# A change to a kernel

A Trainium2 kernel in raw Bass. Each change is traced through the code before it is run; then its result is given, and at the end why.

## The inputs

From the reference program:

~~~python
D_MODEL = 1024
BATCH = 1
SEQ = 256
DEPTH = 1
GRID_W = 64
CTX_LEN = 256
HEAD_DIM = 64
ATTN_HEADS = 8
ATTN_KV_HEADS = 2
GQA_GROUP = ATTN_HEADS // ATTN_KV_HEADS
RET_HEADS = 8
ATTN_WIDTH = ATTN_HEADS * HEAD_DIM
KV_WIDTH = ATTN_KV_HEADS * HEAD_DIM
RET_WIDTH = RET_HEADS * HEAD_DIM
MIX_WIDTH = ATTN_WIDTH + RET_WIDTH
IN_PROJ_WIDTH = ATTN_WIDTH + 2 * KV_WIDTH + 4 * RET_WIDTH
SPLITS = (ATTN_WIDTH, ATTN_WIDTH + KV_WIDTH, ATTN_WIDTH + 2 * KV_WIDTH,
          ATTN_WIDTH + 2 * KV_WIDTH + RET_WIDTH, ATTN_WIDTH + 2 * KV_WIDTH + 2 * RET_WIDTH,
          ATTN_WIDTH + 2 * KV_WIDTH + 3 * RET_WIDTH)
FFN_HIDDEN = -(-8 * D_MODEL // (3 * 256)) * 256
N_MOD = 6
QBLOCK = 128
RET_CHUNK = 128
ROPE_BASE = 10000.0
ATTN_SCALE = HEAD_DIM ** -0.5
EPS = 1e-6
D_MIX = D_MODEL
HGRN_W = D_MIX // 2
CONV_W = D_MIX - HGRN_W
HGRN_HEADS = 4
HGRN_DV = HGRN_W // HGRN_HEADS
HGRN_DK = 128
HGRN_F = HGRN_HEADS * HGRN_DK
CONV_GROUPS = 8
CONV_K = 3
CHUNK = 64
def setup_inputs(seed=0):
    out = dict(first_inputs(seed))
    for name, value in second_inputs(seed + 1).items():
        if name != "x":
            out[name + "_2"] = value
    return out
def setup_inputs(seed=0):
    import zlib
    import numpy as np
    out = dict(_drawn_inputs(seed))
    spreads = {}
    factors = {'g_post_mix': 2.733,
     'g_post_ffn': 2.841,
     'q_norm_g': 8.0,
     'k_norm_g': 8.0,
     'ffn1_norm_2': 5.902,
     'mix_norm_2': 2.919,
     'lb_param_2': 8.0,
     'hgrn_out_norm_2': 8.0,
     'xattn_norm_2': 8.0,
     'mem_norm_2': 8.0,
     'ffn2_norm_2': 24.046,
     'final_norm_2': 8.085}
    for name, (base, spread) in spreads.items():
        noise = np.random.default_rng([zlib.crc32(name.encode()), seed]).standard_normal(out[name].shape)
        drawn = base * np.exp(spread * noise) if base else spread * noise
        out[name] = __import__('jax').numpy.asarray(drawn.astype(out[name].dtype))
    for name, factor in factors.items():
        out[name] = (out[name] * factor).astype(out[name].dtype)
    return out
~~~

## The kernel

This version passes the check below. Parts that the changes do not touch are left out, as marked.

~~~python
from contextlib import ExitStack
import numpy as np
import concourse.bass as bass
from concourse import mybir
F32 = mybir.dt.float32
F32R = mybir.dt.float32r
I32 = mybir.dt.int32
ALU = mybir.AluOpType
ACT = mybir.ActivationFunctionType
AX = mybir.AxisListType
P = 128
T = 256
TB = T // P
D = 1024
KC = D // P
HD = 64
HEADS = 8
KV_HEADS = 2
GROUP = HEADS // KV_HEADS
PAIRS = HEADS // 2
FFN = 2816
UP = FFN // 256
# ... lines 23 to 27 left out
RING = 3
LEVELS = 7
W_KV = 0
W_IN = W_KV + 8
W_OUT = W_IN + 11
W_UP = [W_OUT + 4, 0, 0]
W_DN = [W_UP[0] + 2 * UP, 0, 0]
# ... lines 35 to 43 left out
N_MOD = 24
MOD_A = 8
STREAM = [("w", W_KV)]
# ... lines 47 to 53 stand in the diff
    for _ in range(IN_MODS[_j]):
        STREAM.append(("mod", _m))
        _m += 1
# ... lines 57 to 63 stand in the diff
_at = 0
for _name, _n in [("g_pre_mix", 8), ("g_post_mix", 8), ("g_pre_ffn", 8), ("g_post_ffn", 8), ("b_mod", 48),
                  ("ffn1_norm", 8), ("mix_norm", 8), ("xattn_norm", 8), ("mem_norm", 8), ("ffn2_norm", 8),
# ... lines 67 to 77 left out
def shape_constants():
    i = np.arange(P, dtype=np.float32)
    ident = np.eye(P, dtype=np.float32)
# ... lines 81 to 91 left out
    cos, sin = np.cos(ang), np.sin(ang)
    tiles = lambda a: a.reshape(TB, P, HD).transpose(1, 0, 2).reshape(P, TB * HD)
# ... lines 94 to 96 left out
    src, dst = np.arange(P)[:, None], np.arange(P)[None, :]
# ... lines 98 to 107 left out
class BankPlan:
# ... lines 109 to 112 left out
    def streamed(self, name, bank):
        self.of[name] = (bank, self.fills[bank], None)
        self.fills[bank] += 1
    def signalled(self, name, bank):
        self.of[name] = (bank, self.fills[bank], self.signals[bank])
        self.fills[bank] += 1
        self.signals[bank] += 1
FIRST_T = [(stage, 2 * half + e) for half in range(2) for stage in ("xT", "ctxT") for e in range(2)]
def plan_banks():
    plan = BankPlan()
    def transposes(stage, n):
        for q in range(n):
            plan.signalled((stage, q), 5 + q % 2)
# ... lines 126 to 134 left out
        for tb in range(TB):
# ... lines 136 to 139 left out
        for tb in range(TB):
            plan.streamed(("kv", c, tb), (c % 2) * 2 + tb)
    plan.streamed("mod_a", 7)
    transposes("keyT", 4)
# ... lines 144 to 150 stand in the diff
    plan.signalled("states", 4)
# ... lines 152 to 170 stand in the diff
    for q in range(4):
        plan.signalled(("gain_row", q), 4 + q % 2)
    for q in range(2):
# ... lines 174 to 179 left out
    for part, banks in [("zf", [0, 1]), ("zq", [2, 3]), ("zi", [0, 1]), ("zc", [2, 3]), ("zu", [0, 1]),
                        ("zb", [2, 3]), ("zg", [0, 1])]:
        for tb, bank in enumerate(banks):
# ... lines 183 to 203 left out
        for tb in range(TB):
# ... lines 205 to 207 left out
        for tb in range(TB):
# ... lines 209 to 211 left out
        for tb in range(TB):
            plan.signalled(("mscores", h, tb), [4, 7][tb])
        plan.signalled(("mprobsT", h), 5 + h % 2)
    for half in range(2):
        for tb in range(TB):
# ... lines 217 to 219 left out
        for tb in range(TB):
# ... lines 221 to 224 left out
def two_blocks_kernel(nc, io):
    plan = plan_banks()
# ... lines 227 to 229 left out
    def sem(name):
        if name not in named:
            named[name] = sems.enter_context(nc.semaphore(name))
        return named[name]
    with sems, stack:
# ... lines 235 to 240 left out
        hT_hi = sb("hT_hi", [P, KC, T], F32R)
        hT_lo = sb("hT_lo", [P, KC, T], F32R)
# ... lines 243 to 258 left out
        ident = fixed[:, 0:P]
# ... lines 260 to 286 left out
        qaT, kaT = carve(0, PAIRS, T), carve(1024, KV_HEADS, 4 * P)
        qrT = carve(2048, PAIRS, T)
        krT = xn[:].rearrange("p b d -> p (b d)").rearrange("p (h t) -> p h t", t=T)
        acc_a = carve(0, 2, 2, 512)
        const1 = carve(at, N_CONST1); at += N_CONST1
        vr = carve(at, 4, 512); ctx_in = carve(at, TB, D); at += 2048
# ... lines 293 to 298 stand in the diff
        qan = carve(at, TB, 512); at += 1024
# ... lines 300 to 305 stand in the diff
        state = shifted_T[:].rearrange("p a (h c) -> p a h c", c=HD)
        ctx_decay = sb("ctx_decay", [P, 4, HEADS])
        lg_rows = sb("lg_rows", [P, 16])
        lg_pairs = sb("lg_pairs", [P, 8])
# ... lines 310 to 315 left out
        def c1(name, a=0, b=None):
            lo, hi = CONST1[name]
            return const1[:, lo + a:(lo + b if b is not None else hi)]
# ... lines 319 to 341 left out
        bank = [stack.enter_context(nc.psum_tensor(f"bank{b}", [P, 512], F32)) for b in range(8)]
# ... lines 343 to 349 left out
        def free(eng, name):
            b, k, _ = plan.of[name]
            if k:
                eng.wait_ge(bank_read[b], k)
            return bank[b]
        def filled(eng, name):
            b, _, s = plan.of[name]
            eng.wait_ge(bank_full[b], s + 1)
            return bank[b]
        def read_out(eng, name):
            b, k, _ = plan.of[name]
            eng.wait_ge(bank_read[b], k + 1)
        def bank_of(name):
            return bank[plan.of[name][0]]
        def full_sem(name):
            return bank_full[plan.of[name][0]]
        def read_sem(name):
            return bank_read[plan.of[name][0]]
# ... lines 368 to 380 left out
        def product_done(eng, name, c):
# ... lines 382 to 386 left out
            unit = W_DN[name[1]] + UP - 1 if name[0] == "down" else last[name[0]] + step[name[0]] * c
# ... lines 388 to 393 left out
        def _(sp):
# ... lines 395 to 411 left out
            with sp.Fori(0, first // RING - 1) as i:
                for j in range(RING):
                    u0 = HEAD_UNITS + RING + j
                    sp.wait_ge(split_ready, i * RING + (W_OUT + j + 1))
                    sp.dma_start(raw[:, u0 % RING, :], io["weights"][bass.ds(i * RING + u0, 1)].rearrange("a p n -> (a p) n"))\
                        .then_inc(raw_ready[u0 % RING], 16)
# ... lines 418 to 422 left out
        def _(pool):
            def low_part(v_slot, u_slot, count):
                pool.wait_ge(hi_ready, count)
                pool.tensor_tensor(w_lo[:, v_slot, :], raw[:, u_slot, :], w_hi[:, v_slot, :].bitcast(F32),
                                   ALU.subtract).then_inc(split_ready, 1)
# ... lines 428 to 434 left out
        def _(act):
            chained = [0]
            def chain(ins):
                chained[0] += 1
                ins.then_inc(sem("act_chain"), 1)
                act.wait_ge(sem("act_chain"), chained[0])
            def high_part(v_slot, u_slot, loads, used, waits=True):
                act.wait_ge(raw_ready[u_slot], loads)
                if waits:
                    act.wait_ge(split_used, used)
                act.activation(w_hi[:, v_slot, :], raw[:, u_slot, :], ACT.Copy).then_inc(hi_ready, 1)
            split = [0]
            def split_to(n):
                while split[0] < min(n, N_W):
                    v = split[0]
                    u = RAW_AT[("w", v)]
                    high_part(v % RING, u % RING, 16 * (u // RING + 1), v - RING + 1, v >= RING)
                    split[0] += 1
            def split_behind(p):
# ... lines 454 to 460 stand in the diff
                act.wait_ge(split_used, v + 1)
            norms = [0]
            def norm_stats(src, ready):
# ... lines 464 to 468 left out
                act.activation(xn_junk[0], src[:, 0, :], ACT.Square, accum_out=ssq[:, 0:1]).then_inc(sem("norm_ss_a"), 1)
                act.wait_ge(sem("norm_ss_a"), n + 1)
                act.wait_ge(sem("norm_ss_v"), n + 1)
                act.activation(rms[:, :], ssq[:, :], ACT.Sqrt, scale=1.0 / D, bias=eps[:, 0:1]).then_inc(sem("norm_rms"), 1)
                act.wait_ge(sem("norm_rstd"), n + 1)
            xn_junk = [rows[:, 0, :]]
            def norm_scale(src, dst):
                act.activation(dst[:, 0, :], src[:, 0, :], ACT.Copy, scale=rstd[:, 0:1]).then_inc(sem("xn_a"), 1)
            def split_T(stage, gain=None, shifted=False, hi=hT_hi, n=4, qs=None, first=0):
                for q in qs or range(n):
                    if shifted:
                        act.wait_ge(sem("full_T"), shifts[0] + 1)
                        act.activation(hi[:, 2 * q:2 * q + 2, :], shift_buf(shifts[0]), ACT.Copy).then_inc(sem("T_hi"), 1)
# ... lines 482 to 484 left out
                    if gain is None:
                        act.activation(hi[:, first + 2 * q:first + 2 * q + 2, :].rearrange("p a t -> p (a t)"), b[:, :], ACT.Copy)\
                            .then_inc(sem("T_hi"), 1)
                    else:
                        act.activation(hi[:, 2 * q, :], b[:, 0:T], ACT.Copy, scale=gain[:, 2 * q:2 * q + 1])
                        act.activation(hi[:, 2 * q + 1, :], b[:, T:2 * T], ACT.Copy, scale=gain[:, 2 * q + 1:2 * q + 2])\
                            .then_inc(sem("T_hi"), 1)
            shifts = [0]
            def copy_out(name, dst, func=ACT.Copy, n=512, scale=1.0):
                act.activation(dst, bank_of(name)[:, 0:n], func, scale=scale).then_inc(read_sem(name), 1)
            act.wait_ge(sem("eps_set"), 1)
            act.wait_ge(sem("cols_loaded"), 16)
            act.activation(silu_c[:].rearrange("p k c -> p (k c)"), col("cond"), ACT.Silu).then_inc(sem("silu_c"), 1)
            act.activation(lg_rows[:, :], col("decay_rows"), ACT.Exp).then_inc(sem("lg_exp"), 1)
            act.activation(lg_pairs[:, :], col("decay_pairs"), ACT.Exp).then_inc(sem("lg_exp"), 1)
# ... lines 500 to 507 left out
            for c in range(4):
# ... lines 509 to 512 left out
                for tb in range(TB):
                    dst = (mem_k if c < 2 else memV)[:, tb, (c % 2) * 512:(c % 2 + 1) * 512]
# ... lines 515 to 518 left out
                if c == 2:
                    act.wait_ge(sem("lg_neg"), 2)
                    act.wait_ge(sem("const1_loaded"), 16)
                    for fb in range(2):
                        for jb in range(TB):
                            a = act.activation(ctx_decay[:, 2 * fb + jb, :], lg_rows[:, 8 * fb:8 * fb + 8], ACT.Exp,
                                               scale=c1("ctx_dist", 2 * fb + jb, 2 * fb + jb + 1))
                            a.then_inc(sem("ctx_decay"), 1)
            split_to(W_IN + 1)
            for q in range(4):
                b = filled(act, ("keyT", q))
                act.activation(memKT[:, 2 * q:2 * q + 2, :].rearrange("p a t -> p (a t)"), b[:, :], ACT.Copy)\
                    .then_inc(read_sem(("keyT", q)), 1)
            for n in range(4):
# ... lines 533 to 539 stand in the diff
                    for tile in range(4):
                        copy_out((part, tile), staged[:, tile, :])
# ... lines 542 to 544 left out
                elif part == "kava":
                    for tile in range(4):
                        copy_out((part, tile), kava[:, tile, :], n=256)
# ... lines 548 to 567 stand in the diff
                    half = slice(64 * e, 64 * e + 64)
                    ins = act.activation(krT.rearrange("p (n e) t -> p n e t", e=2)[half, 2 * q:2 * q + 2, e, :],
                                         b[half, :].rearrange("p (n t) -> p n t", t=T), ACT.Copy)
                ins.then_inc(read_sem(("krT", q)), 1)
            b = filled(act, ("kaT", 0))
            for e in range(2):
# ... lines 574 to 584 stand in the diff
                    filled(act, ("probsT", s - 2))
                act.activation(probs[:, s % 2, :], bank_of(("scores", s))[:, :], ACT.Exp, scale=HD ** -0.5,
# ... lines 587 to 616 stand in the diff
            act.wait_ge(sem("ret_var"), 1)
            act.activation(head_rms[:, :], head_ss[:, :], ACT.Sqrt, scale=1.0 / HD, bias=eps[:, 0:1])\
                .then_inc(sem("ret_rms"), 1)
            split_to(W_OUT + 4)
            for q in range(4):
                b = filled(act, ("gain_row", q))
                act.activation(rows[:, q // 2, (q % 2) * 512:(q % 2 + 1) * 512], b[:, :], ACT.Copy)\
                    .then_inc(read_sem(("gain_row", q)), 1)
# ... lines 625 to 635 left out
            def ffn(f):
                up, dn = W_UP[f], W_DN[f]
                def silu_gate(c, before):
                    act.wait_ge(split_used, before)
                    for tb in range(TB):
                        act.activation(gate[:, c % 3, tb, :], bank[(c % 3) * 2 + tb][:, 0:256], ACT.Silu,
                                       scale=rstd[:, tb:tb + 1] if f else 1.0)\
# ... lines 643 to 781 left out
        def _(dve):
            chained = [0]
            def chain(ins):
                chained[0] += 1
                ins.then_inc(sem("dve_chain"), 1)
                dve.wait_ge(sem("dve_chain"), chained[0])
# ... lines 788 to 800 left out
            hi_seen = [0]
            shifts = [0]
            shifted_names = []
            def shifted_T_parts(parts):
# ... lines 805 to 817 left out
                def low(n, name, shift, hi, lo):
                    hi_seen[0] += 1
                    dve.wait_ge(sem("T_hi"), hi_seen[0])
                    k = slice(2 * name[1], 2 * name[1] + 2)
                    dve.tensor_tensor(lo[:, k, :], shift_buf(n), hi[:, k, :].bitcast(F32), ALU.subtract)\
                        .then_inc(read_sem(name), 1)
# ... lines 824 to 829 left out
            def split_T(stage, gain=None, shift=None, hi=hT_hi, lo=hT_lo, n=4, first=0):
# ... lines 831 to 833 left out
                for q in range(n):
                    name = (stage, q)
                    hi_seen[0] += 1
                    dve.wait_ge(sem("T_hi"), hi_seen[0])
                    b = bank_of(name)
                    if gain is None:
                        k = slice(first + 2 * q, first + 2 * q + 2)
                        dve.tensor_tensor(lo[:, k, :], b[:, :].rearrange("p (a t) -> p a t", t=T),
                                          hi[:, k, :].bitcast(F32), ALU.subtract).then_inc(read_sem(name), 1)
                    else:
                        for e in range(2):
                            k = 2 * q + e
                            ins = dve.scalar_tensor_tensor(out=lo[:, k, :], in0=b[:, e * T:(e + 1) * T],
                                                           scalar=gain[:, k:k + 1], in1=hi[:, k, :].bitcast(F32),
# ... lines 848 to 857 stand in the diff
                                        ALU.mult))
                if len(dst.shape) == 4:
                    a = a.rearrange("p (k j) d -> p k j d", k=KV_HEADS)
                    b = b.rearrange("p (k j) d -> p k j d", k=KV_HEADS)
                dve.tensor_tensor(dst, a, b, ALU.add).then_inc(sem("rope_done"), 1)
                ropes[0] += 1
                dve.wait_ge(sem("rope_done"), ropes[0])
            heads = lambda ap: ap.rearrange("p (h d) -> p h d", d=HD)
# ... lines 866 to 873 left out
            dve.tensor_scalar(lg_pairs[:, :], lg_pairs[:, :], -1.0, None, ALU.mult).then_inc(sem("lg_neg"), 1)
            def weigh_mod(m):
                u, c, half = RAW_AT[("mod", m)], m // 2, m % 2
                dve.wait_ge(raw_ready[u % RING], 16 * (u // RING + 1))
                if half == 0 and (2 <= c < MOD_A // 2 or c >= MOD_A // 2 + 2):
                    if c - 2 in MOD_STEPS:
                        filled(dve, ("mod_col", c - 2))
                    else:
                        dve.wait_ge(sem("mod_col"), c - 1)
                for k in range(4):
                    w = raw[:, u % RING, k * 512:(k + 1) * 512]
                    for cond in range(2 if m < MOD_A else 1):
                        acc = acc_a[:, c % 2, cond, :] if m < MOD_A else acc_b[:, c % 2, :]
                        s = silu_c[:, 4 * half + k, cond:cond + 1]
                        if half == 0 and k == 0:
                            ins = dve.tensor_scalar(acc, w, s, None, ALU.mult)
                        else:
                            ins = dve.scalar_tensor_tensor(out=acc, in0=w, scalar=s, in1=acc, op0=ALU.mult, op1=ALU.add)
                    if k < 3:
                        chain(ins)
                ins.then_inc(mod_used, 1)
                dve.wait_ge(mod_used, m + 1)
# ... lines 896 to 918 left out
            dve.wait_ge(sem("mod_col"), MOD_A // 2)
# ... lines 920 to 923 left out
            dve.tensor_tensor(a_mix[:], a_mix[:], heads_bc(col("g_pre_mix"), 8, 2), ALU.mult).then_inc(read_sem("mod_a"), 1)
# ... lines 925 to 940 left out
            for fb in range(2):
                for jb in range(TB):
# ... lines 943 to 949 stand in the diff
            chain(dve.tensor_tensor(sq, kava[:, :, 0:P], kava[:, :, 0:P], ALU.mult))
            dve.reduce_sum(head_ss[:, 0:8], rope_a.rearrange("p (h d) -> p h d", d=HD), AX.X).then_inc(sem("ka_ss"), 1)
# ... lines 952 to 957 left out
            for tile in range(2):
                dve.tensor_tensor(heads(ka_all[:, tile, :]), heads(kava[:, 2 + tile, 0:P]),
# ... lines 960 to 966 stand in the diff
                ins = dve.memset(kaT[other, e, :], 0.0)
            ins.then_inc(sem("keys_padded"), 1)
# ... lines 969 to 977 left out
            for tb in range(TB):
                ins = dve.tensor_tensor(heads(staged[:, tb, :]), heads(staged[:, tb, :]),
                                        heads_bc(head_rstd[:, tb * 8:tb * 8 + 8], HEADS, HD), ALU.mult)
            chain(ins)
# ... lines 982 to 991 stand in the diff
                ins = dve.tensor_copy(state.rearrange("p a (n e) c -> p a n e c", e=2)[half, :, :, e, :],
                                      b[half, :].rearrange("p (a n c) -> p a n c", a=2, c=HD))
            ins.then_inc(read_sem("states"), 1)
            def decay_of(r):
                if r:
                    dve.wait_ge(sem("decay_mat"), r)
                chain(dve.tensor_scalar(decay_arg, c1("fwd_dist"), lg_rows[:, r:r + 1], None, ALU.mult))
                dve.scalar_tensor_tensor(out=decay_arg, in0=c1("bwd_dist"), scalar=lg_rows[:, 8 + r:9 + r], in1=decay_arg,
                                         op0=ALU.mult, op1=ALU.add).then_inc(sem("decay_arg"), 1)
            def negative_max(s, name, n, scale):
                b = filled(dve, name)
                chain(dve.reduce_max(row_max[:, s:s + 1], b[:, 0:n], AX.X))
                dve.tensor_scalar(row_max[:, s:s + 1], row_max[:, s:s + 1], -scale, None, ALU.mult).then_inc(sem("neg_max"), 1)
# ... lines 1005 to 1009 left out
            def mod_column(cs, name):
                b = bank_of(name)
                ins = dve.tensor_tensor(mod[:, 4 * cs[0]:4 * cs[-1] + 4, 0], b[:, 0:4 * len(cs)],
                                        col("b_mod", 4 * cs[0], 4 * cs[-1] + 4), ALU.add)
                ins.then_inc(read_sem(name), 1)
# ... lines 1015 to 1054 stand in the diff
                dve.tensor_tensor(gain_diag[g].rearrange("p (k t) -> p k t", t=P), over_heads(ident, KC, P),
# ... lines 1056 to 1067 stand in the diff
                chain(dve.reduce_sum(row_max[:, tb * 8:tb * 8 + 8], heads(b[:, :]), AX.X))
                chain(dve.tensor_scalar(row_max[:, tb * 8:tb * 8 + 8], row_max[:, tb * 8:tb * 8 + 8], -1.0 / HD, None, ALU.mult))
                ins = dve.tensor_tensor(heads(xn[:, tb, 512:1024]), heads(b[:, :]),
# ... lines 1071 to 1078 left out
            for tb in range(TB):
                v = xn[:, tb, 512:1024]
                chain(dve.tensor_tensor(heads(v), heads(v), heads_bc(head_rstd[:, tb * 8:tb * 8 + 8], HEADS, HD), ALU.mult))
                dve.tensor_tensor(v, v, silu_gr[:, tb, :], ALU.mult).then_inc(read_sem(("ret", tb)), 1)
            split_T("mixT", n=2, first=4)
            def post_norm(y, name, g):
                for c in range(2):
                    product_done(dve, name, c)
                    dve.tensor_copy(y[:, 1, c * 512:(c + 1) * 512], bank_of((*name, 1, c))[:, :])\
                        .then_inc(read_sem((*name, 1, c)), 1)
# ... lines 1089 to 1263 left out
        def _(pe):
# ... lines 1265 to 1268 left out
            def unit(v, ready, tiles, ks, n, first, last, slot=None):
                pe.wait_ge(split_ready, ready)
                s = v % RING
                for hi, lo, tb, out in tiles:
                    for e, k in enumerate(ks):
                        t = slice(tb * P, (tb + 1) * P)
                        w = slice(e * n, (e + 1) * n)
                        ins = three(out[:, 0:n], hi[:, k, t], lo[:, k, t], w_hi[:, s, w], w_lo[:, s, w],
                                    first and e == 0, last and e == len(ks) - 1)
                ins.then_inc(split_used, 1)
            def project(v, names, tiles=None, halves=(0, 1), ready=None):
                tiles = tiles or [(hT_hi, hT_lo, 0), (hT_hi, hT_lo, 1)]
                for n, half in enumerate(halves):
                    if ready:
                        ready(half)
                    if n == 0:
                        outs = [free(pe, name) for name in names]
# ... lines 1286 to 1302 left out
            def transposes(stage, src, n=4, qs=None):
                for q in qs or range(n):
                    b = free(pe, (stage, q))
                    for e in range(2):
                        for tb in range(TB):
                            ins = pe.transpose(b[:, e * T + tb * P:e * T + (tb + 1) * P],
                                               src[:, tb, (2 * q + e) * P:(2 * q + e + 1) * P], ident)
                    ins.then_inc(full_sem((stage, q)), 1)
# ... lines 1311 to 1320 left out
            def mod_columns_b(c):
                pe.wait_ge(mod_used, 2 * c + 2)
                if c in MOD_STEPS:
                    free(pe, ("mod_col", c))
                    mod_columns(("mod_col", c), c, [acc_b[:, c % 2, :]]).then_inc(full_sem(("mod_col", c)), 1)
                else:
                    mod_columns("mod_b", c, [acc_b[:, c % 2, :]], 4 * (c - 4)).then_inc(sem("mod_col"), 1)
# ... lines 1328 to 1340 left out
            def first_transposes(names):
                for stage, q in names:
                    b = free(pe, (stage, q))
                    for e in range(2):
                        for tb in range(TB):
                            ins = pe.transpose(b[:, e * T + tb * P:e * T + (tb + 1) * P],
                                               (xn if stage == "xT" else rows)[:, tb, (2 * q + e) * P:(2 * q + e + 1) * P], ident)
                    ins.then_inc(full_sem((stage, q)), 1)
# ... lines 1349 to 1356 stand in the diff
                            for q in range(2):
                                read_out(pe, (stage, 2 * j + q))
                    if e == 0:
                        outs = [free(pe, (part, t)) for t in range(len(tiles))]
                    if j == 2:
                        free(pe, "mod_b")
                    if 3 <= j < 8:
                        mod_columns_b(MOD_A // 2 + j - 3)
# ... lines 1365 to 1371 stand in the diff
            for fb in range(2):
                for h in range(HEADS):
                    o = b[64 * (h % 2):64 * (h % 2) + 64, fb * 256 + (h // 2) * HD:fb * 256 + (h // 2 + 1) * HD]
                    for jb in range(TB):
# ... lines 1376 to 1390 stand in the diff
            def scores(s):
                h, tb = s // 2, s % 2
                j, kv = h % GROUP, h // GROUP
                b = free(pe, ("scores", s))
                pe.matmul(b[:, :], qaT[:, j, tb * P:(tb + 1) * P], kaT[:, kv, :],
                          start=True, stop=True).then_inc(full_sem(("scores", s)), 1)
# ... lines 1397 to 1406 left out
            def retained(r):
                read_out(pe, ("ret_scores", r))
                pe.wait_ge(sem("q_decayed"), 2 * (r // 2) + 2)
                read_out(pe, "states")
                for ib in range(TB):
                    o = free(pe, ("ret", ib))[:, r * HD:(r + 1) * HD]
                    for jb in range(TB):
                        pe.matmul(o, ret_p[:, r % 2, jb * T + ib * P:jb * T + (ib + 1) * P], vr[:, jb, r * HD:(r + 1) * HD],
                                  start=(jb == 0), stop=False)
                    for fb in range(2):
# ... lines 1417 to 1455 stand in the diff
                b = free(pe, ("gain_row", q))
                pe.matmul(b[:, :], ones, gain_diag[q // 2][:, (q % 2) * 512:(q % 2 + 1) * 512], start=True, stop=True)\
                    .then_inc(full_sem(("gain_row", q)), 1)
            for q in range(2):
                read_out(pe, ("ret", q))
            for q in range(2):
                b = free(pe, ("mixT", q))
                for e in range(2):
                    for tb in range(TB):
                        k = 4 + 2 * q + e
                        ins = pe.transpose(b[:, e * T + tb * P:e * T + (tb + 1) * P], xn[:, tb, k * P:(k + 1) * P], ident)
# ... lines 1467 to 1473 stand in the diff
                    for half in range(2):
                        if inputs:
                            inputs(half)
# ... lines 1477 to 1576 left out
            for step in range(8):
                k, half = step // 2, step % 2
                v = W_IN2 + 6 + step
                if half == 0:
                    outs = [free(pe, (parts[k], tb)) for tb in range(TB)]
# ... lines 1582 to 1667 left out
def lay_out(a):
# ... lines 1669 to 1680 left out
    kr, vr, qa, qr, gr = (cut(w_in, at) for at in (1280, 1792, 0, 768, 2304))
# ... lines 1682 to 1693 left out
    units = {"w": w, "mod": mods}
# ... lines 1695 to 1707 left out
    tiles = lambda v: v[0].reshape(TB, P, D).transpose(1, 0, 2)
# ... lines 1709 to 1730 left out
~~~

## The check

Each version is built for the chip and then run in the instruction-level simulator with its race detector on. The run must end, and the outputs must be finite and agree with the reference within bounds. A version can fail by a data race, a semaphore race, a deadlock, NaN or inf, wrong values, a read of memory that it has not written, or a refusal by the build. The simulator fills memory that was never written with NaN and refuses most reads of bytes that still belong to an earlier tile.

## Change 1, to the kernel above

~~~diff
--- before.py
+++ after.py
@@ -47,7 +47,7 @@
 for _v in range(W_KV + 1, W_IN):
     STREAM += [("w", _v), ("mod", _v - W_KV - 1)]
 STREAM.append(("mod", MOD_A - 1))
-IN_MODS = [0, 2, 2, 2, 2, 2, 1, 1, 0, 0, 0]
+IN_MODS = [0, 2, 2, 2, 2, 2, 2, 0, 0, 0, 0]
 _m = MOD_A
 for _j in range(11):
     STREAM.append(("w", W_IN + _j))
@@ -57,7 +57,9 @@
 STREAM += [("mod", m) for m in range(_m, N_MOD)]
 STREAM += [("w", v) for v in range(W_OUT, N_W)]
 MODS_IN = (MOD_A + sum(IN_MODS)) // 2
-MOD_STEPS = {MODS_IN + n: 2 + 2 * n for n in range(N_MOD // 2 - MODS_IN)}
+MOD_STEPS = {MODS_IN + n: 8 + 4 * n for n in range(N_MOD // 2 - MODS_IN)}
+UNIT_STEPS = {1: 7, 4: 8, 7: 9, 10: 10}
+QR_STEP, GR_STEP = 5, 11
 HEAD_UNITS = W_OUT + N_MOD
 RAW_AT = {unit: u for u, unit in enumerate(STREAM)}
 COLS = {}
@@ -144,7 +146,7 @@
     for n, name in enumerate(FIRST_T):
         plan.signalled(name, 4 + n % 4)
     for part, banks in [("kr", [0, 1, 2, 3]), ("vr", [4, 5, 6, 0]), ("kava", [1, 2, 3, 4]),
-                        ("qa", [5, 6]), ("qr", [0, 1]), ("gr", [2, 3])]:
+                        ("qa", [5, 6])]:
         for tile, bank in enumerate(banks):
             plan.streamed((part, tile), bank)
     plan.streamed("mod_b", 7)
@@ -152,19 +154,23 @@
     transposes("krT", 2)
     transposes("kaT", 1)
     transposes("qaT", 2)
-    transposes("qrT", 2)
     for s in range(2 * HEADS):
         plan.signalled(("scores", s), s % 2)
-        if s % 2 == 0:
-            plan.signalled(("ret_scores", s // 2), 3)
+        if UNIT_STEPS.get(s) in (7, 9):
+            for tb in range(TB):
+                plan.streamed(("qr" if UNIT_STEPS[s] == 7 else "gr", tb), 6 + tb)
         plan.signalled(("probsT", s), 2)
         for c, step in MOD_STEPS.items():
             if step == s:
                 plan.signalled(("mod_col", c), 3)
+    for q in range(2):
+        plan.signalled(("qrT", q), 3)
     plan.streamed(("att", 0), 4)
     plan.streamed(("att", 1), 5)
     plan.streamed(("ret", 0), 6)
     plan.streamed(("ret", 1), 7)
+    for r in range(HEADS):
+        plan.signalled(("ret_scores", r), 4 + r % 2)
     for c in range(2):
         for tb in range(TB):
             plan.streamed(("mix_out", tb, c), tb * 2 + c)
@@ -293,6 +299,7 @@
         kava = carve(at, 4, 256); at += 1024
         staged = carve(at, 4, 512); mem_in = carve(at, TB, D)
         decay_arg, decay_mat = carve(at, 384), carve(at + 384, 384)
+        decay_mats = [decay_mat]
         q_dec = carve(at + 768, 2, T); q_decayed = carve(at + 1280, 2, T); at += 2048
         krn = carve(at, TB, 512); y_mix = carve(at, TB, D); at += 1024
         qrn = carve(at, TB, 512); at += 1024
@@ -300,6 +307,7 @@
         gain_diag = [krn.rearrange("p a n -> p (a n)"), qan.rearrange("p a n -> p (a n)")]
         k_fb = carve(at, 2, TB, 512); mem_k = carve(at, TB, D)
         ret_p, probs = carve(at, 2, 2 * T), carve(at + 1024, 2, 512); at += 2048
+        decay_mats.append(probs[:, 0, 0:384])
         rope_a, rope_b = carve(at, 512), carve(at + 512, 512); probsT = carve(at, 2, 4 * P); at += 1024
         silu_gr = carve(at, TB, 512); tables = carve(at, 4, TB * HD); at += 1024
         ka_all = carve(at, 4, P); at += 512
@@ -454,7 +462,7 @@
                 passed = RAW_AT[("w", p + 1)]
                 reach = lambda v: all(STREAM[u][0] == "w" or u < passed for u in range(RAW_AT[("w", v)] - RING + 1))
                 n = p + 1
-                while n < min(p + 1 + RING, W_OUT) and reach(n):
+                while n < min(p + 1 + RING, W_IN + 8) and reach(n):
                     n += 1
                 split_to(n)
             def used(v):
@@ -533,7 +541,7 @@
                 if n == 2:
                     split_to(W_IN + 2)
                 split_T(None, shifted=True, hi=[hT_hi, hcT_hi][n % 2], qs=[2 * (n // 2), 2 * (n // 2) + 1])
-            for part, v, n in [("kr", 0, 2), ("vr", 2, 2), ("kava", 4, 1), ("qa", 5, 2), ("qr", 7, 2), ("gr", 9, 2)]:
+            for part, v, n in [("kr", 0, 2), ("vr", 2, 2), ("kava", 4, 1), ("qa", 5, 2)]:
                 split_behind(W_IN + v + n - 1)
                 used(W_IN + v + n - 1)
                 if part == "kr":
@@ -548,20 +556,13 @@
                     act.wait_ge(sem("ka_ss"), 1)
                     act.activation(head_rms[:, 0:8], head_ss[:, 0:8], ACT.Sqrt, scale=1.0 / HD, bias=eps[:, 0:1])\
                         .then_inc(sem("ka_rms"), 1)
-                elif part == "qa":
+                else:
                     act.wait_ge(sem("kr_done"), 1)
                     for tb in range(TB):
                         copy_out((part, tb), staged[:, tb, :])
                     act.wait_ge(sem("qa_ss"), 1)
                     act.activation(head_rms[:, :], head_ss[:, :], ACT.Sqrt, scale=1.0 / HD, bias=eps[:, 0:1])\
                         .then_inc(sem("qa_rms"), 1)
-                elif part == "qr":
-                    for tb in range(TB):
-                        copy_out((part, tb), staged[:, 2 + tb, :])
-                else:
-                    act.wait_ge(sem("rope_done"), 6)
-                    for tb in range(TB):
-                        copy_out((part, tb), silu_gr[:, tb, :], ACT.Silu)
             for q in range(2):
                 b = filled(act, ("krT", q))
                 for e in range(2):
@@ -574,11 +575,12 @@
                 half = slice(64 * e, 64 * e + 64)
                 ins = act.activation(kaT[half, e, :], b[half, :], ACT.Copy)
             ins.then_inc(read_sem(("kaT", 0)), 1)
-            for name, dst in [("qaT", qaT), ("qrT", qrT)]:
+            def queries_out(name, dst):
                 for q in range(2):
                     b = filled(act, (name, q))
                     act.activation(dst[:, 2 * q:2 * q + 2, :].rearrange("p a t -> p (a t)"), b[:, :], ACT.Copy)\
                         .then_inc(read_sem((name, q)), 1)
+            queries_out("qaT", qaT)
             def attention_probs(s):
                 act.wait_ge(sem("neg_max"), s + 1)
                 if s >= 2:
@@ -587,30 +589,47 @@
                                bias=row_max[:, s:s + 1], accum_out=row_sum[:, s:s + 1]).then_inc(read_sem(("scores", s)), 1)
             attention_probs(0)
             for s in range(2 * HEADS):
-                r = s // 2
                 if s + 1 < 2 * HEADS:
                     attention_probs(s + 1)
-                if s == 2 * HEADS - 3:
-                    split_to(W_OUT + RING)
-                if s % 2 == 0:
-                    act.wait_ge(sem("decay_arg"), r + 1)
-                    if r:
-                        read_out(act, ("ret_scores", r - 1))
-                    act.activation(decay_mat, decay_arg, ACT.Exp).then_inc(sem("decay_mat"), 1)
-                    if r % 2 == 0:
-                        if r:
-                            act.wait_ge(sem("q_decayed"), r)
-                        act.activation(q_dec[:, 0, :], c1("from_start"), ACT.Exp, scale=lg_pairs[:, r // 2:r // 2 + 1])
-                        act.activation(q_dec[:, 1, :], c1("to_end"), ACT.Exp, scale=lg_pairs[:, 4 + r // 2:5 + r // 2])\
-                            .then_inc(sem("q_dec"), 1)
                 b = filled(act, ("probsT", s))
                 if s >= 2:
                     act.wait_ge(sem("att_step"), s - 1)
                 act.activation(probsT[:, s % 2, :], b[:, :], ACT.Copy).then_inc(read_sem(("probsT", s)), 1)
+                if s - 1 in UNIT_STEPS:
+                    split_to(min(W_IN + UNIT_STEPS[s - 1] + 1 + RING, W_OUT))
+                if s == QR_STEP:
+                    used(W_IN + 8)
+                    for tb in range(TB):
+                        copy_out(("qr", tb), staged[:, 2 + tb, :])
+                if s == GR_STEP:
+                    act.wait_ge(sem("rope_done"), 6)
+                    used(W_IN + 10)
+                    for tb in range(TB):
+                        copy_out(("gr", tb), silu_gr[:, tb, :], ACT.Silu)
+                if s == 2 * HEADS - 3:
+                    split_to(W_OUT + RING)
+            queries_out("qrT", qrT)
+            def decays(r):
+                act.wait_ge(sem("decay_arg"), r + 1)
+                if r >= 2:
+                    read_out(act, ("ret_scores", r - 2))
+                act.activation(decay_mats[r % 2], decay_arg, ACT.Exp).then_inc(sem("decay_mat"), 1)
+            def query_decays(r):
+                if r:
+                    act.wait_ge(sem("q_decayed"), r)
+                act.activation(q_dec[:, 0, :], c1("from_start"), ACT.Exp, scale=lg_pairs[:, r // 2:r // 2 + 1])
+                act.activation(q_dec[:, 1, :], c1("to_end"), ACT.Exp, scale=lg_pairs[:, 4 + r // 2:5 + r // 2])\
+                    .then_inc(sem("q_dec"), 1)
+            decays(0)
+            query_decays(0)
             act.wait_ge(sem("att_step"), 2 * HEADS)
             for tb in range(TB):
                 act.activation(hT_hi[:, 0:4, tb * P:(tb + 1) * P], bank_of(("att", tb))[:, :].rearrange("p (a t) -> p a t", t=P),
                                ACT.Copy).then_inc(sem("T_hi"), 1)
+            for r in range(1, HEADS):
+                decays(r)
+                if r % 2 == 0:
+                    query_decays(r)
             for tb in range(TB):
                 act.wait_ge(sem("ret_centred"), tb + 1)
                 act.activation(probs[:, tb, :], xn[:, tb, 512:1024], ACT.Square).then_inc(sem("ret_sq"), 1)
@@ -848,10 +867,9 @@
                                                            op0=ALU.mult, op1=ALU.subtract)
                         ins.then_inc(read_sem(name), 1)
             ropes = [0]
-            def rope(src, cos, sin, dst, n):
+            def rope(src, cos, sin, dst, n, scratch=(rope_a, rope_b)):
                 v = src.rearrange("p (h d) -> p h d", d=HD)
-                a = rope_a[:, 0:n * HD].rearrange("p (h d) -> p h d", d=HD)
-                b = rope_b[:, 0:n * HD].rearrange("p (h d) -> p h d", d=HD)
+                a, b = (t[:, 0:n * HD].rearrange("p (h d) -> p h d", d=HD) for t in scratch)
                 dve.tensor_tensor(a, v, over_heads(cos, n, HD), ALU.mult)
                 dve.tensor_tensor(b[:, :, 0:HD // 2], v[:, :, HD // 2:HD], over_heads(sin[:, 0:HD // 2], n, HD // 2), ALU.mult)
                 chain(dve.tensor_tensor(b[:, :, HD // 2:HD], v[:, :, 0:HD // 2], over_heads(sin[:, HD // 2:HD], n, HD // 2),
@@ -943,7 +961,7 @@
                     ins = dve.tensor_tensor(heads(k_fb[:, fb, jb, :]), heads(staged[:, 2 + jb, :]),
                                             heads_bc(ctx_decay[:, 2 * fb + jb, :], HEADS, HD), ALU.mult)
             ins.then_inc(sem("kr_done"), 1)
-            for m in range(MOD_A + 4, MOD_A + 10):
+            for m in range(MOD_A + 4, MOD_A + 8):
                 weigh_mod(m)
             read_out(dve, ("kava", 3))
             sq = rope_a.rearrange("p (a b) -> p a b", b=P)
@@ -960,7 +978,7 @@
                                   over_heads(col("qk_gain", HD, 2 * HD), KV_HEADS, HD), ALU.mult)
                 rope(kava[:, tile, 0:P], tables[:, 2, tile * HD:(tile + 1) * HD], tables[:, 3, tile * HD:(tile + 1) * HD],
                      heads(ka_all[:, 2 + tile, :]), KV_HEADS)
-            for m in range(MOD_A + 10, 2 * MODS_IN):
+            for m in range(MOD_A + 8, MOD_A + 10):
                 weigh_mod(m)
             for e in range(2):
                 other = slice(64 * (1 - e), 64 * (1 - e) + 64)
@@ -982,10 +1000,8 @@
             for tb in range(TB):
                 rope(staged[:, tb, :], tables[:, 0, tb * HD:(tb + 1) * HD], tables[:, 1, tb * HD:(tb + 1) * HD],
                      qan[:, tb, :].rearrange("p (j k d) -> p k j d", k=KV_HEADS, d=HD), HEADS)
-            read_out(dve, ("qr", 1))
-            for tb in range(TB):
-                rope(staged[:, 2 + tb, :], c1("rope_cos", tb * HD, (tb + 1) * HD), c1("rope_sin", tb * HD, (tb + 1) * HD),
-                     heads(qrn[:, tb, :]), HEADS)
+            for m in range(MOD_A + 10, 2 * MODS_IN):
+                weigh_mod(m)
             b = filled(dve, "states")
             for e in range(2):
                 half = slice(64 * e, 64 * e + 64)
@@ -1015,40 +1031,55 @@
                 read_out(dve, name)
             dve.wait_ge(sem("mod_col"), MODS_IN)
             mod_column(list(range(MOD_A // 2, MODS_IN)), "mod_b")
-            decay_of(0)
+            def retention_queries():
+                read_out(dve, ("qr", 1))
+                filled(dve, ("krT", 1))
+                for tb in range(TB):
+                    rope(staged[:, 2 + tb, :], c1("rope_cos", tb * HD, (tb + 1) * HD), c1("rope_sin", tb * HD, (tb + 1) * HD),
+                         heads(qrn[:, tb, :]), HEADS, (krn[:, 0, :], krn[:, 1, :]))
             negative_max(0, ("scores", 0), 512, HD ** -0.5)
             for s in range(2 * HEADS):
-                r = s // 2
                 if s + 1 < 2 * HEADS:
                     negative_max(s + 1, ("scores", s + 1), 512, HD ** -0.5)
                 normalise(s)
-                if s % 2 == 0:
-                    dve.wait_ge(sem("decay_mat"), r + 1)
-                    chain(dve.tensor_tensor(decay_mat[:, P:2 * P], decay_mat[:, P:2 * P], ident, ALU.add))
-                    b = filled(dve, ("ret_scores", r))
-                    if r >= 2:
-                        dve.wait_ge(sem("ret_step"), r - 1)
-                    for jb in range(TB):
-                        ins = dve.scalar_tensor_tensor(out=ret_p[:, r % 2, jb * T:(jb + 1) * T], in0=b[:, jb * T:(jb + 1) * T],
-                                                       scalar=HD ** -0.5, in1=decay_mat[:, (1 - jb) * P:(3 - jb) * P],
-                                                       op0=ALU.mult, op1=ALU.mult)
-                    ins.then_inc(read_sem(("ret_scores", r)), 1)
-                    if r % 2 == 0:
-                        dve.wait_ge(sem("q_dec"), r // 2 + 1)
-                        read_out(dve, ("qrT", 1))
-                        if r:
-                            dve.wait_ge(sem("ret_step"), r)
-                        for fb in range(2):
-                            dve.tensor_tensor(q_decayed[:, fb, :], qrT[:, r // 2, :], q_dec[:, fb, :], ALU.mult)\
-                                .then_inc(sem("q_decayed"), 1)
-                    if r < HEADS - 1:
-                        decay_of(r + 1)
                 for c, step in MOD_STEPS.items():
                     if s in (step - 2, step - 1):
                         weigh_mod(2 * c + s - step + 2)
                     elif step == s:
                         filled(dve, ("mod_col", c))
                         mod_column([c], ("mod_col", c))
+                if s == QR_STEP + 4:
+                    retention_queries()
+                if s == 2 * HEADS - 2:
+                    decay_of(0)
+            for tb in range(TB):
+                hi_seen[0] += 1
+                dve.wait_ge(sem("T_hi"), hi_seen[0])
+                t = slice(tb * P, (tb + 1) * P)
+                dve.tensor_tensor(hT_lo[:, 0:4, t], bank_of(("att", tb))[:, :].rearrange("p (a t) -> p a t", t=P),
+                                  hT_hi[:, 0:4, t].bitcast(F32), ALU.subtract).then_inc(read_sem(("att", tb)), 1)
+            for r in range(HEADS):
+                if r % 2 == 0:
+                    dve.wait_ge(sem("q_dec"), r // 2 + 1)
+                    read_out(dve, ("qrT", 1))
+                    if r:
+                        dve.wait_ge(sem("ret_step"), r)
+                    for fb in range(2):
+                        dve.tensor_tensor(q_decayed[:, fb, :], qrT[:, r // 2, :], q_dec[:, fb, :], ALU.mult)\
+                            .then_inc(sem("q_decayed"), 1)
+                dve.wait_ge(sem("decay_mat"), r + 1)
+                m = decay_mats[r % 2]
+                chain(dve.tensor_tensor(m[:, P:2 * P], m[:, P:2 * P], ident, ALU.add))
+                b = filled(dve, ("ret_scores", r))
+                if r >= 2:
+                    dve.wait_ge(sem("ret_step"), r - 1)
+                for jb in range(TB):
+                    ins = dve.scalar_tensor_tensor(out=ret_p[:, r % 2, jb * T:(jb + 1) * T], in0=b[:, jb * T:(jb + 1) * T],
+                                                   scalar=HD ** -0.5, in1=m[:, (1 - jb) * P:(3 - jb) * P],
+                                                   op0=ALU.mult, op1=ALU.mult)
+                ins.then_inc(read_sem(("ret_scores", r)), 1)
+                if r < HEADS - 1:
+                    decay_of(r + 1)
             dve.tensor_tensor(gain_col[:, 0, :], mod[:, 16:24, 0], col("g_post_mix"), ALU.mult)
             chain(dve.tensor_tensor(gain_col[:, 1, :], mod[:, 40:48, 0], col("g_post_ffn"), ALU.mult))
             for g in range(2):
@@ -1056,12 +1087,6 @@
                                   heads_bc(gain_col[:, g, :], KC, P), ALU.mult).then_inc(sem("gain_diag"), 1)
             chain(dve.tensor_scalar(a_ffn[:, :], mod[:, 32:40, 0], 1.0, None, ALU.add))
             chain(dve.tensor_tensor(a_ffn[:, :], a_ffn[:, :], col("g_pre_ffn"), ALU.mult))
-            for tb in range(TB):
-                hi_seen[0] += 1
-                dve.wait_ge(sem("T_hi"), hi_seen[0])
-                t = slice(tb * P, (tb + 1) * P)
-                dve.tensor_tensor(hT_lo[:, 0:4, t], bank_of(("att", tb))[:, :].rearrange("p (a t) -> p a t", t=P),
-                                  hT_hi[:, 0:4, t].bitcast(F32), ALU.subtract).then_inc(read_sem(("att", tb)), 1)
             dve.wait_ge(sem("ret_step"), HEADS)
             for tb in range(TB):
                 b = bank_of(("ret", tb))
@@ -1349,8 +1374,7 @@
             first_transposes(FIRST_T)
             both = [(hT_hi, hT_lo, 0), (hT_hi, hT_lo, 1), (hcT_hi, hcT_lo, 0), (hcT_hi, hcT_lo, 1)]
             j = 0
-            for part, units, tiles in [("kr", 2, both), ("vr", 2, both), ("kava", 1, both), ("qa", 2, both[:2]),
-                                       ("qr", 2, both[:2]), ("gr", 2, both[:2])]:
+            for part, units, tiles in [("kr", 2, both), ("vr", 2, both), ("kava", 1, both), ("qa", 2, both[:2])]:
                 for e in range(units):
                     if j < 2:
                         for stage in ("xT", "ctxT"):
@@ -1365,7 +1389,8 @@
                     ks, n = (range(4 * e, 4 * e + 4), 512) if units == 2 else (range(8), 256)
                     unit(W_IN + j, W_IN + j + 1, [(*t, o) for t, o in zip(tiles, outs)], ks, n, e == 0, e == units - 1)
                     j += 1
-            mod_columns_b(MODS_IN - 1)
+            for c in range(MOD_A // 2 + 4, MODS_IN):
+                mod_columns_b(c)
             pe.wait_ge(sem("kr_done"), 1)
             read_out(pe, ("vr", 3))
             b = free(pe, "states")
@@ -1376,15 +1401,14 @@
                         ins = pe.matmul(o, k_fb[:, fb, jb, h * HD:(h + 1) * HD], vr[:, 2 + jb, h * HD:(h + 1) * HD],
                                         start=(jb == 0), stop=(jb == 1))
             ins.then_inc(full_sem("states"), 1)
-            pe.wait_ge(sem("rope_done"), 8)
+            pe.wait_ge(sem("rope_done"), 6)
             transposes("krT", krn, 2)
             b = free(pe, ("kaT", 0))
             for tile in range(4):
                 ins = pe.transpose(b[:, tile * P:(tile + 1) * P], ka_all[:, tile, :], ident)
             ins.then_inc(full_sem(("kaT", 0)), 1)
             transposes("qaT", qan, 2)
-            transposes("qrT", qrn, 2)
-            for name, n in (("krT", 2), ("kaT", 1), ("qaT", 2), ("qrT", 2)):
+            for name, n in (("krT", 2), ("kaT", 1), ("qaT", 2)):
                 for q in range(n):
                     read_out(pe, (name, q))
             pe.wait_ge(sem("keys_padded"), 1)
@@ -1417,39 +1441,53 @@
                         ins = pe.matmul(o, q_decayed[:, fb, ib * P:(ib + 1) * P], state[:, fb, r, :],
                                         start=False, stop=(fb == 1))
                 ins.then_inc(sem("ret_step"), 1)
+            def input_unit(j):
+                part, e = ("qr", "gr")[(j - 7) // 2], (j - 7) % 2
+                outs = [(free(pe, (part, tb)) if e == 0 else bank_of((part, tb))) for tb in range(TB)]
+                unit(W_IN + j, W_IN + j + 1, [(hT_hi, hT_lo, tb, outs[tb]) for tb in range(TB)], range(4 * e, 4 * e + 4), 512,
+                     e == 0, e == 1)
             scores(0)
             for s in range(2 * HEADS):
                 if s + 1 < 2 * HEADS:
                     scores(s + 1)
-                if s % 2 == 0:
-                    r = s // 2
-                    b = free(pe, ("ret_scores", r))
-                    for jb in range(TB):
-                        ins = pe.matmul(b[:, jb * T:(jb + 1) * T], krT[:, r, jb * P:(jb + 1) * P], qrT[:, r // 2, :],
-                                        start=True, stop=True)
-                    ins.then_inc(full_sem(("ret_scores", r)), 1)
                 if s:
                     weighted(s - 1)
+                if s in UNIT_STEPS:
+                    input_unit(UNIT_STEPS[s])
                 pe.wait_ge(sem("probs_ready"), s + 1)
                 b = free(pe, ("probsT", s))
                 for kb in range(4):
                     ins = pe.transpose(b[:, kb * P:(kb + 1) * P], probs[:, s % 2, kb * P:(kb + 1) * P], ident)
                 ins.then_inc(full_sem(("probsT", s)), 1)
-                if s % 2 == 1:
-                    retained(s // 2)
                 for c, step in MOD_STEPS.items():
                     if step == s:
                         mod_columns_b(c)
+                if s == 2 * HEADS - 2:
+                    pe.wait_ge(sem("rope_done"), 8)
+                    for q in range(2):
+                        transposes("qrT", qrn, qs=[q])
             weighted(2 * HEADS - 1)
-            read_out(pe, ("att", 0))
-            read_out(pe, ("att", 1))
-            def mix_out(half):
-                for c in range(2):
-                    v = W_OUT + 2 * half + c
-                    outs = [(free(pe, ("mix_out", tb, c)) if half == 0 else bank_of(("mix_out", tb, c))) for tb in range(TB)]
-                    unit(v, v + 1, [(hT_hi, hT_lo, tb, outs[tb]) for tb in range(TB)], range(4 * half, 4 * half + 4), 512,
-                         half == 0, half == 1)
-            mix_out(0)
+            def retention_scores(r):
+                b = free(pe, ("ret_scores", r))
+                for jb in range(TB):
+                    ins = pe.matmul(b[:, jb * T:(jb + 1) * T], krT[:, r, jb * P:(jb + 1) * P], qrT[:, r // 2, :],
+                                    start=True, stop=True)
+                ins.then_inc(full_sem(("ret_scores", r)), 1)
+            def mix_out(half, c):
+                v = W_OUT + 2 * half + c
+                outs = [(free(pe, ("mix_out", tb, c)) if half == 0 else bank_of(("mix_out", tb, c))) for tb in range(TB)]
+                unit(v, v + 1, [(hT_hi, hT_lo, tb, outs[tb]) for tb in range(TB)], range(4 * half, 4 * half + 4), 512,
+                     half == 0, half == 1)
+            for q in range(2):
+                read_out(pe, ("qrT", q))
+            retention_scores(0)
+            for r in range(HEADS):
+                if r + 1 < HEADS:
+                    retention_scores(r + 1)
+                if r == 4:
+                    mix_out(0, 0)
+                retained(r)
+            mix_out(0, 1)
             for q in range(4):
                 if q % 2 == 0:
                     pe.wait_ge(sem("gain_diag"), q // 2 + 1)
@@ -1467,7 +1505,8 @@
                 ins.then_inc(full_sem(("mixT", q)), 1)
             for q in range(2):
                 read_out(pe, ("mixT", q))
-            mix_out(1)
+            for c in range(2):
+                mix_out(1, c)
             def ffn(f, stage):
                 up, dn = W_UP[f], W_DN[f]
                 def up_chunk(c, ready, frees, inputs=None):
~~~

### Trace

1. The hunks in order.
- `IN_MODS` moves two mod units earlier. `MOD_STEPS` starts at step 8 with stride 4, and `UNIT_STEPS`, `QR_STEP` and `GR_STEP` are new.
- Bank plan: qr and gr move to banks 6 and 7 inside the score loop, both qrT fills go to bank 3, and ret_scores go to banks 4 and 5 after att.
- SBUF: `decay_mats` gains `probs[:, 0, 0:384]`.
- ACT: the split limit becomes `W_IN + 8`. The qr and gr copies move into the loop at s=5 and s=11. `queries_out("qrT", qrT)` and the decays come after the loop.
- DVE: `rope` takes a scratch argument, the mod weighing is regrouped, `retention_queries` runs at s=9, `decay_of(0)` at s=14, and the retention loop follows the score loop.
- PE: the projection stops at qa. Units 7 to 10 run at s=1, 4, 7, 10, the qrT transposes at s=14, retention after the loop, and `mix_out` is cut by c.

2. Stream and counts. The sum of `IN_MODS` is 12 before and after, so `MODS_IN` = (8+12)/2 = 10 and `MOD_STEPS` = {10: 8, 11: 12}. The stream tail is W_IN+6, m18, m19, W_IN+7, +8, +9, +10, m20 to m23, W_OUT. Unit order and `HEAD_UNITS` are unchanged.

3. Can the three-slot raw ring stall in the projection?
- W_IN+6 comes after m17, whose slot needs m15. DVE weighs m12 to m15 right after kr_done, before it waits for kava.
- m14 waits for `mod_col` 6, which PE raises at j=4 once vr tile 0 has been copied from bank 4.
- ACT in its vr part splits up to W_IN+5. That needs m15 loaded, so m13 weighed, which needs `mod_col` 5 from j=3.
- W_IN+7 comes after m19, whose slot needs m17. DVE weighs m16 and m17 after the ka ropes, which need only ACT's kava part.

No cycle appears here. The head of the SP loop is left out; its order of loads follows `STREAM`.

4. `mod_columns_b`: j=3..6 gives c=4..7, and the added loop `for c in range(MOD_A // 2 + 4, MODS_IN)` gives 8 and 9. DVE weighs m18 and m19 before `filled(dve, "states")`, so PE's wait for `mod_used` 20 is met. `rope_done` stands at 6 after two kr, two ka and two qa ropes, as PE now expects.

5. Loop units.
- PE at s=1 runs unit 7 in banks 6 and 7. Bank 7 was freed by the mod_b read, which DVE does before its loop.
- ACT at s=2 calls `split_to(min(W_IN+7+1+3, W_OUT))` = W_OUT. W_IN+10 there needs W_IN+7 used, which PE does at s=1.
- Unit 8 runs at s=4, and ACT copies qr at s=5. Unit 9 at s=7 waits for that copy in `free`. Unit 10 runs at s=10 and ACT copies gr at s=11.

This closes.

6. Late mods. DVE weighs m20 and m21 at s=6 and 7, and m22 and m23 at s=10 and 11. m20 needs W_IN+8's raw slot, split at s=2. PE fills mod_col 10 at s=8 and mod_col 11 at s=12, and DVE reads each at the same s. `split_to(W_OUT + RING)` at ACT s=13 needs m23 and W_IN+10, both done by then.

7. Does `retention_queries` overwrite live data? Its scratch is `krn[:, 0, :]` and `krn[:, 1, :]`, read by the krT transposes. `filled(dve, ("krT", 1))` orders it behind the last of them; the Trainium skill's page on TensorE states that matmuls complete in program order. It reads staged tiles 2 and 3, which ACT wrote at s=5, behind `read_out(dve, ("qr", 1))`. decay_arg and q_dec lie over staged, but `decay_of(0)` comes at s=14 and ACT's q_dec write waits for it. This holds.

8. Can PE get through both qrT transposes at s=14? The plan lines are `for q in range(2): plan.signalled(("qrT", q), 3)`, so both fills use bank 3. Let F be the fill number of qrT 0. Then qrT 1 has fill number F+1.
- PE, inside the s loop, runs `if s == 2 * HEADS - 2:` and then `transposes("qrT", qrn, qs=[q])` for q=0 and q=1. Each `qs` is a non-empty list, so each call handles just its own q.
- `transposes` begins with `b = free(pe, (stage, q))`, which does `eng.wait_ge(bank_read[b], k)`. For q=0 it needs F reads of bank 3, the last being DVE's mod_col 11 read at s=12. That is met.
- For q=1 it needs F+1 reads, so qrT 0 must have been read.

9. Who reads qrT 0? Only `queries_out("qrT", qrT)` on ACT, with `.then_inc(read_sem((name, q)), 1)`. That call stands after the whole `for s in range(2 * HEADS)` loop. DVE uses the SBUF copy after `read_out(dve, ("qrT", 1))` and increments nothing for it.

ACT at s=15 executes `b = filled(act, ("probsT", s))`. The probsT 15 transposes are issued by PE at s=15, after the qrT block of s=14. PE waits at qrT 1 for ACT's read of qrT 0, while ACT waits at probsT 15 for PE.

10. Could bank 3 hold a spare read count that lets PE pass? Each fill of bank 3 printed here is read once: kr tile 3 and kava tile 2 by `copy_out`, mod_col 10 and 11 by `mod_column`. The change removes the old ret_scores fills together with their reads. A spare count would also have broken the waits in `free`. Some early plan lines are left out, but the helpers keep one read per fill. The plan leaves no slack.

Could ACT be past s=15 by another route? `wait_ge` blocks its in-order queue and probsT 15 has a single producer. DVE cannot help: it can reach normalise(15) and then stops at `T_hi`, which ACT sets only after its loop.

11. Remaining places, briefly.
- `decays(1)` writes probs slot 0 after `att_step` 16, so the attention reads of it are over. ACT's later Square into probs waits for `ret_centred`, which follows DVE's retention loop.
- ret_scores 0 in bank 4 waits for the att read, and DVE now does that read before its retention loop.
- `decays(r)` frees its matrix through `ret_scores r-2`.

None of these adds an earlier fault, and none is reached.

12. Weighing: the cycle in steps 8 and 9 does not depend on timing. At s=14 PE needs the read of qrT 0, and ACT gives it only after PE's s=15. No race or bad value was found before that point. The forecast is that the run stops with PE waiting on bank 3 for qrT 1 and ACT waiting for probsT 15.

Verdict before the run: it deadlocks (chance of passing: 3 in 100).

### Result

The version deadlocked.

~~~text
DeadlockException: Deadlock detected!
simulate(): machine quiescent with 16 timeline(s) still parked — deadlock:
  Core 0: PE waits for ACT, ACT waits for PE.
  The program has branches, so an instruction said to be still to come may never run.
  Core 0: PE is stuck at I-3902 (Matmult, kernel.py:1333): bank3_read (Sem111) is 6 and must be >= 7. ACT I-536 (Activation, kernel.py:581) would add 1, but comes 2 instructions after I-533, where ACT is stuck; 18 more instructions would add to it.
  Core 0: ACT is stuck at I-533 (EventSemaphore, just before kernel.py:597): bank2_full (Sem102) is 15 and must be >= 16. PE I-3917 (Matmult, kernel.py:1460) would add 1, but comes 13 instructions after I-3902, where PE is stu
~~~

## Trying a fix

Steps 8 and 9 found this fault: PE's `bank3_read` 6 against 7 is qrT 1 awaiting qrT 0's read, and ACT's `bank2_full` 15 against 16 is probsT 15. The repair must issue probsT 15 before qrT 1; both stay in bank 3, so the plan stands.

~~~diff
--- before.py
+++ after.py
@@ -1463,8 +1463,7 @@
                     if step == s:
                         mod_columns_b(c)
-                if s == 2 * HEADS - 2:
+                if s >= 2 * HEADS - 2:
                     pe.wait_ge(sem("rope_done"), 8)
-                    for q in range(2):
-                        transposes("qrT", qrn, qs=[q])
+                    transposes("qrT", qrn, qs=[s - (2 * HEADS - 2)])
             weighted(2 * HEADS - 1)
             def retention_scores(r):
~~~

At s=15 PE now issues probsT 15 before it waits for the read of qrT 0. ACT can copy probsT 15, leave its loop and read qrT 0, which releases qrT 1. Fill order and counts in bank 3 are unchanged. The risk is a fault in the retention loop or later, which the deadlock hid; the printed waits there appear to close, but some consumers are left out. A pass is likely. Chance of passing: 85 in 100.

The patched version passed the check.

The run confirms that this order ends and passes the check; it was not run on a chip. The patch cures the fault and keeps the change, giving up only that qrT 1's transposes come before those of probsT 15. "The repair must issue probsT 15 before qrT 1" is false: ACT could instead read qrT 0 before it waits for probsT 15, or the plan could give qrT 1 another free bank. "both stay in bank 3" is true only of the two qrT fills: the plan puts every probsT fill in bank 2.

## Why change 1 failed

The rule comes from the code: a wait blocks its in-order stream, so an increment that sits behind a wait cannot arrive until that wait is met. Here each of the two waits needs an increment that sits behind the other, so neither is ever met. Before the change, `transposes("qrT", 2)` in the plan gave the two fills banks 5 and 6, and both were issued and read before the score loop.

A chip would hang too: the Trainium skill's page on debugging hangs lists unsatisfiable semaphore waits as a cause.

The trace in hindsight. The forecast before the run was right, by the right cause; steps 8 and 9 decided it.

Step 1 is false in "`IN_MODS` moves two mod units earlier". The seventh entry becomes 2 and pulls only m19 ahead of W_IN+7; m18 stays right behind W_IN+6.

Step 2 is false in "Unit order and `HEAD_UNITS` are unchanged": m19 and W_IN+7 swap, though its own list is right.

Step 10 names four fills of bank 3 and omits kv, `(c % 2) * 2 + tb`. With c=1 and c=3 at tb=1 there are six, which matches the message's count. Its claim of no slack rested partly on left-out plan lines, and the result settles it.

To carry over. When an engine must wait for the read of one fill before it makes the next fill of the same bank, check that this read is not placed, directly or through other engines, behind a wait for something the filling engine issues only after the second fill. Do this whenever fills, their reads or their banks are moved, as when reads are moved out of a loop that the fills stay in.
